# A change to a kernel

A Trainium2 kernel in raw Bass. Each change is traced through the code before it is run; then its result is given, and at the end why.

## The inputs

From the reference program:

~~~python
D_MODEL = 1024
BATCH = 1
SEQ = 512
DEPTH = 1
DEC_BATCH = 1
DEC_SEQ = 1024
PAST_LEN = 128
D_RWKV = 512
RWKV_HEAD = 64
RWKV_HEADS = D_RWKV // RWKV_HEAD
W_LORA = 32
A_LORA = 32
G_LORA = 96
GN_EPS = 64e-5
C_CONV = 512
CONV_W = 31
LN_EPS = 1e-5
N_BRANCHES = 2
N_EXPERTS = 16
D_FF_EXPERT = 1024
CAPACITY_FACTOR = 2
RMS_EPS = 1e-6
RWKV_COLS = 3 * D_RWKV + 2 * W_LORA + 2 * A_LORA + G_LORA
IN_COLS = RWKV_COLS + 2 * C_CONV + N_BRANCHES * D_MODEL
kernel_name = "hybrid_rwkv7_conformer_ec_moe_encoder"
_drawn_inputs = setup_inputs
def setup_inputs(seed: int = 0) -> dict:
    key = jax.random.key(seed)
    ks = jax.random.split(key, 32)
    L, D, E, F = DEPTH, D_MODEL, N_EXPERTS, D_FF_EXPERT
    f32 = jnp.float32
    nrm = lambda k, shape, s: jax.random.normal(k, shape, f32) * s
    return {
        "x_prompt": nrm(ks[0], (BATCH, SEQ, D), 1.0),
        "x_sample": nrm(ks[1], (DEC_BATCH, DEC_SEQ, D), 1.0),
        "norm_mix": 1.0 + nrm(ks[2], (L, D), 0.05),
        "w_in": nrm(ks[3], (L, D, IN_COLS), D ** -0.5),
        "shift_mu_prev": jax.random.uniform(ks[4], (L, RWKV_COLS), f32, 0.0, 0.5),
        "shift_mu_next": jax.random.uniform(ks[5], (L, RWKV_COLS), f32, 0.0, 0.5),
        "decay_w0": jax.random.uniform(ks[6], (L, 2, D_RWKV), f32, -5.0, -1.0),
        "decay_up": nrm(ks[7], (L, 2, W_LORA, D_RWKV), 0.1),
        "iclr_a0": nrm(ks[8], (L, 2, D_RWKV), 0.1),
        "iclr_up": nrm(ks[9], (L, 2, A_LORA, D_RWKV), 0.1),
        "gate_up": nrm(ks[10], (L, G_LORA, D_RWKV), G_LORA ** -0.5),
        "k_k": 0.85 + nrm(ks[11], (L, D_RWKV), 0.05),
        "k_a": 1.0 + nrm(ks[12], (L, D_RWKV), 0.05),
        "r_k": nrm(ks[13], (L, RWKV_HEADS, RWKV_HEAD), 0.1),
        "lnx_w": 1.0 + nrm(ks[14], (L, D_RWKV), 0.05),
        "lnx_b": nrm(ks[15], (L, D_RWKV), 0.02),
        "w_o_rwkv": nrm(ks[16], (L, D_RWKV, D), D_RWKV ** -0.5),
        "dw_kernel": nrm(ks[17], (L, CONV_W, C_CONV), CONV_W ** -0.5),
        "dw_bias": nrm(ks[18], (L, C_CONV), 0.02),
        "conv_ln_w": 1.0 + nrm(ks[19], (L, C_CONV), 0.05),
        "conv_ln_b": nrm(ks[20], (L, C_CONV), 0.02),
        "w_o_conv": nrm(ks[21], (L, C_CONV, D), C_CONV ** -0.5),
        "w_out": nrm(ks[22], (L, D, D), D ** -0.5),
        "norm_ffn": 1.0 + nrm(ks[23], (L, D), 0.05),
        "router_w": nrm(ks[24], (L, D, E), D ** -0.5),
        "router_b": nrm(ks[25], (L, E), 0.01),
        "exp_w_gate": nrm(ks[26], (L, E, D, F), D ** -0.5),
        "exp_w_up": nrm(ks[27], (L, E, D, F), D ** -0.5),
        "exp_w_down": nrm(ks[28], (L, E, F, D), F ** -0.5),
        "norm_final": 1.0 + nrm(ks[29], (D,), 0.05),
    }
def setup_inputs(seed=0):
    import zlib
    import numpy as np
    out = dict(_drawn_inputs(seed))
    spreads = {}
    factors = {'decay_up': 4.592,
     'iclr_a0': 3.725,
     'k_k': 3.644,
     'k_a': 2.898,
     'lnx_w': 3.434,
     'lnx_b': 7.835,
     'dw_bias': 4.051,
     'conv_ln_b': 5.72,
     'router_b': 25.484,
     'conv_ln_w': 3.485,
     'norm_ffn': 2.703}
    for name, (base, spread) in spreads.items():
        noise = np.random.default_rng([zlib.crc32(name.encode()), seed]).standard_normal(out[name].shape)
        drawn = base * np.exp(spread * noise) if base else spread * noise
        out[name] = __import__('jax').numpy.asarray(drawn.astype(out[name].dtype))
    for name, factor in factors.items():
        out[name] = (out[name] * factor).astype(out[name].dtype)
    return out
~~~

## The kernel

This version passes the check below. Parts that the changes do not touch are left out, as marked.

~~~python
import numpy as np
import concourse.bass as bass
from concourse import mybir
from contextlib import ExitStack
F32 = mybir.dt.float32
U32 = mybir.dt.uint32
F32R = mybir.dt.float32r
ALU = mybir.AluOpType
ACT = mybir.ActivationFunctionType
AXIS = mybir.AxisListType
P = 128
D = 1024
KD = D // P
# ... lines 14 to 29 left out
CAP = [2 * T_PROMPT // E, 2 * T_SAMPLE // E]
# ... lines 31 to 71 left out
        after = t[:, None] > t[None, :] if d == 0 else t[:, None] < t[None, :]
# ... lines 73 to 187 left out
AHEAD, RING, LEVELS = 4, 5, 2
# ... lines 189 to 243 left out
def scan_front(nc, a, g):
# ... lines 245 to 354 left out
    def invert_first(dve, ch):
        tt = nc.vector.tensor_tensor
        dve.wait_ge(e.l_g[0], 16 * 4)
        low, x = e.GB[0], e.XB[0][:, :, 1, :]
        ch.link(tt(x, low[:], mk("eye", 0, BASE * BASE).rearrange("p (r c) -> p r c", c=BASE), ALU.add))
        for q in range(BASE - 2, 0, -1):
            right = BASE - 1 - q
            part = e.outer_v[:, 0:q, 0:right]
            ch.link(tt(part, low[:, 0:q, q:q + 1].to_broadcast([P, q, right]),
# ... lines 364 to 370 left out
def project(nc, a, g, block, e):
    with ExitStack() as ctx:
# ... lines 373 to 376 left out
        w_high = [sb(f"w_high{j}", [P, KD * P], F32R) for j in range(2)]
        w_low = [sb(f"w_low{j}", [P, KD * P], F32R) for j in range(2)]
# ... lines 379 to 409 left out
        up_in, w_in, w_high_done, w_split = sem("p_up_in"), sem("p_w_in"), sem("p_w_high_done"), sem("p_w_split")
# ... lines 411 to 462 left out
        def _(sp):
            def load(t):
                if t >= 1:
                    sp.wait_ge(w_split, t)
# ... lines 467 to 549 left out
        def _(pe):
# ... lines 551 to 564 left out
            def first(t, b, k):
                c = slice(k * P, (k + 1) * P)
                nc.tensor.matmul(bank(t, b)[:], w_high[t][:, c], h_high[:, k, tok(b)],
                                 start=(k == 0), stop=False)
                nc.tensor.matmul(bank(t, b)[:], w_high[t][:, c], h_low[:, k, tok(b)], start=False, stop=False)
                return nc.tensor.matmul(bank(t, b)[:], w_low[t][:, c], h_high[:, k, tok(b)],
# ... lines 571 to 576 left out
            def product(t, k):
                c = slice(k * P, (k + 1) * P)
                for b in range(NB):
                    nc.tensor.matmul(bank(t, b)[:], w_high[t % 2][:, c], h_high[:, k, tok(b)],
                                     start=(k == 0), stop=False)
                for b in range(NB):
                    nc.tensor.matmul(bank(t, b)[:], w_high[t % 2][:, c], h_low[:, k, tok(b)],
                                     start=False, stop=False)
                for b in range(NB):
                    mm = nc.tensor.matmul(bank(t, b)[:], w_low[t % 2][:, c], h_high[:, k, tok(b)],
# ... lines 587 to 635 left out
            for b in range(NB):
                for t in range(2):
                    if b == 0:
                        pe.wait_ge(w_split, t + 1)
# ... lines 640 to 669 left out
            for t in range(2, N_TILES):
                pe.wait_ge(w_split, t + 1)
# ... lines 672 to 685 left out
        def _(pool):
            tt = nc.gpsimd.tensor_tensor
            def low(t):
                pool.wait_ge(w_high_done, t + 1)
                tt(w_low[t % 2][:], w[:], w_high[t % 2][:].bitcast(F32), ALU.subtract).then_inc(w_split, 1)
            def h_rest(b):
                for n in (1, 2):
                    pool.wait_ge(h_high_done, 4 * b + n + 1)
                    c = slice(2 * n, 2 * n + 2)
                    tt(h_low[:, c, tok(b)], x[b][:, c, :], h_high[:, c, tok(b)].bitcast(F32), ALU.subtract)\
                        .then_inc(h_low_p, 1)
            def exclusive(p):
                pool.wait_ge(v_scan, p + 1)
                tt(f0, f2, f0, ALU.subtract).then_inc(l_excl, 1)
# ... lines 700 to 711 left out
            low(0)
            h_rest(0)
            low(1)
            h_rest(1)
            h_rest(2)
            for s in range(1, N_TILES + 1):
                if s + 1 < N_TILES:
                    low(s + 1)
# ... lines 720 to 724 left out
        def _(act):
            def load(t):
                act.wait_ge(w_split, t)
                act.dma_start(w[:], a["w_in"][ORDER[t], :, :]).then_inc(w_in, 16)
            def high(t):
# ... lines 730 to 732 left out
                nc.scalar.activation(w_high[t % 2][:], w[:], ACT.Copy).then_inc(w_high_done, 1)
# ... lines 734 to 901 left out
        def _(dve):
# ... lines 903 to 909 left out
            def low(b, n):
                dve.wait_ge(h_high_done, 4 * b + n + 1)
                c = slice(2 * n, 2 * n + 2)
                tt(h_low[:, c, tok(b)], x[b][:, c, :], h_high[:, c, tok(b)].bitcast(F32), ALU.subtract)\
                    .then_inc(h_low_v, 1)
# ... lines 915 to 922 left out
            for b in range(NB):
                dve.wait_ge(rooted, b + 1)
                scale(b, range(0, 4))
                low(b, 0)
                scale(b, range(4, KD))
                low(b, 3)
            dve.wait_ge(up_split, 1)
            for r in (seg[1], seg[3]):
                tt(up_parts[r, :, :, :, :], up[r, :, :, :, :], up_parts[r, :, :, :, :].bitcast(F32), ALU.subtract)\
# ... lines 932 to 935 left out
            def rank_rest():
                r = rank_rest_rows
                for n in range(2):
                    for d in range(2):
                        dve.wait_ge(rank_high, 2 * n + d + 1)
                        tt(rank[n][d][r, :], dup[r, n, d, :], rank[n][d][r, :].bitcast(F32), ALU.subtract)\
# ... lines 942 to 1062 left out
MIX_TILES = 2 * KD
QT = BLK // P
def scan(nc, a, g, block, e):
    with ExitStack() as ctx:
# ... lines 1067 to 1460 left out
        def _(pool):
# ... lines 1462 to 1464 left out
            def invert(m, half=None):
# ... lines 1466 to 1474 left out
                low, x, scratch = GB[s][r, :, :], XB[s][r, :, 1, :], outer[r, :, :]
                ch.link(tt(x, low, eye[r, :, :], ALU.add))
                for q in range(BASE - 2, 0, -1):
                    right = BASE - 1 - q
                    part = scratch[:, 0:q, 0:right]
                    ch.link(tt(part, low[:, 0:q, q:q + 1].to_broadcast([n, q, right]),
# ... lines 1481 to 1688 left out
def mixing(nc, a, g):
    SLOTS = MIX_TILES * NB
    SEG = 2 * E
    with ExitStack() as ctx:
# ... lines 1693 to 1695 left out
        w_high = [sb(f"x_w_high{j}", [P, D], F32R) for j in range(2)]
        w_low = [sb(f"x_w_low{j}", [P, D], F32R) for j in range(2)]
# ... lines 1698 to 1705 left out
        sq = [sb(f"x_sq{i}", [P, BLK]) for i in range(CT)]
        ya, lnw, lnb = g.ya, g.lnw, g.lnb
        yb = [sb(f"x_yb{j}", [P, DR]) for j in range(2)]
        vt = [sb(f"x_vt{j}", [P, DR]) for j in range(QT)]
        x = [sb(f"x_x{j}", [P, D]) for j in range(2)]
        h = [sb(f"x_h{j}", [P, D]) for j in range(2)]
        norm = sb("x_norm", [P, D])
        sg, gup = sb("x_sg", [GLORA, BLK]), sb("x_gup", [GLORA, DR])
        small = [sb(f"x_small{j}", [P, 4, HEADS]) for j in range(QT)]
        rw, rb = sb("x_rw", [P, KD, E]), sb("x_rb", [P, E])
        lgt = sb("x_lgt", [P, BLK])
        rw_wide, add_groups = sb("x_rw_wide", [P, KD, 2 * E]), sb("x_add_groups", [P, E])
        lg, aff = sb("x_lg", [P, QT, E]), sb("x_aff", [P, QT, E])
        rs = sb("x_rs", [P, 6, QT])
        score, score_p = sb("x_score", [48, BLK]), sb("x_score_p", [48, BLK // 2])
        top, top_p = sb("x_top", [48, CAP[1]]), sb("x_top_p", [48, CAP[0]])
        place, place_p = sb("x_place", [48, CAP[1]], U32), sb("x_place_p", [48, CAP[0]], U32)
        first, first_p = sb("x_first", [48, CAP[1]]), sb("x_first_p", [48, 2 * CAP[0]])
        pick, pick_p = sb("x_pick", [48, CAP[1]]), sb("x_pick_p", [48, CAP[0]])
        diff, diff_p = sb("x_diff", [48, CAP[1]]), sb("x_diff_p", [48, CAP[0]])
        rest, rest_p = sb("x_rest", [48, CAP[1]]), sb("x_rest_p", [48, CAP[0]])
        w_in = [sem(f"x_w_in{j}") for j in range(2)]
        g_in, x0_in = [sem(f"x_g_in{j}") for j in range(3)], [sem(f"x_x0_in{j}") for j in range(3)]
        y_in, yb_in = [sem(f"x_y_in{j}") for j in range(QT)], [sem(f"x_yb_in{j}") for j in range(2)]
        sg_in, gup_in, cv_in, c_in = (sem(f"x_{n}") for n in ("sg_in", "gup_in", "cv_in", "c_in"))
        x_stored, h_stored = [sem(f"x_x_stored{j}") for j in range(2)], [sem(f"x_h_stored{j}") for j in range(2)]
        w_high_done, w_split, tiles, halves = (sem(f"x_{n}") for n in ("w_high_done", "w_split", "tiles", "halves"))
        ab_read, mixed, m_high_done, m_split, x_done = (
            sem(f"x_{n}") for n in ("ab_read", "mixed", "m_high_done", "m_split", "x_done"))
        p_sum, p_weighed, p_shifted = sem("x_p_sum"), sem("x_p_weighed"), sem("x_p_shifted")
        centred, squared, summed, rooted, normed, extra, done, gate, turned, y_high_done, y_split = (
            sem(f"x_{n}") for n in ("centred", "squared", "summed", "rooted", "normed", "extra", "done", "gate",
                                    "turned", "y_high_done", "y_split"))
        c_mean, c_centred, c_squared, c_var, c_rooted, c_normed, c_silu, c_high_done, c_split = (
            sem(f"x_c_{n}") for n in ("mean", "centred", "squared", "var", "rooted", "normed", "silu", "high_done",
                                      "split"))
        scored, lg_copied, lg_turned, x_turned, x_squared, x_copied, x_summed, x_rooted, h_done = (
            sem(f"x_{n}") for n in ("scored", "lg_copied", "lg_turned", "x_turned", "x_squared", "x_copied",
                                    "x_summed", "x_rooted", "h_done"))
        shifted, exped, weighed, aff_t, filled, picked, picked_t, kept = (
            sem(f"x_{n}") for n in ("shifted", "exped", "weighed", "aff_t", "filled", "picked", "picked_t", "kept"))
        inverted, x_scaled = sem("x_inverted"), sem("x_x_scaled")
        x_tile_squared, x_folded, x_table = sem("x_x_tile_squared"), sem("x_x_folded"), sem("x_x_table")
        junk = sb("x_junk", [P, 1])
        rw_done, dve_step = sem("x_rw_done"), sem("x_dve_step")
        tok = lambda n: slice(MIX_ORDER[n] * BLK, (MIX_ORDER[n] + 1) * BLK)
        rows = lambda n, q: slice(MIX_ORDER[n] * BLK + q * P, MIX_ORDER[n] * BLK + (q + 1) * P)
        cols = lambda q: slice(q * P, (q + 1) * P)
        heads = lambda v: v[:].rearrange("p (h c) -> p h c", c=HD)
        each = lambda v: v.unsqueeze(2).to_broadcast([P, HEADS, HD])
        gates = g.gates.rearrange("(s k p) t -> s k p t", s=2, p=P)
        ab_bank = lambda j: (g.bank[2 * (j % 2)], g.bank[2 * (j % 2) + 1])
        out_bank = lambda o: g.bank[o % 4]
        small_bank, turn_bank = g.bank[4], g.bank[6]
        gate_bank = lambda q: g.bank[(5, 7)[q % 2]]
        x_bank = g.banks[:, 5 * BLK:7 * BLK]
        score_bank = g.bank[7]
# ... lines 1763 to 1768 stand in the diff
        squares_at = lambda j: (range(j - KD - 3, j - KD - 2) if KD + 3 <= j < MIX_TILES - 1 else
                                range(4, KD - 1) if j == MIX_TILES - 1 else ())
        with nc.Block() as block:
            @block.sync
            def _(sp):
                def load_w(s):
                    if s >= 2:
                        sp.wait_ge(w_split, s - 1)
                    sp.dma_start(w[s % 2][:], a["w_mix"][s % MIX_TILES, :, :]).then_inc(w_in[s % 2], 16)
                def load_gates(i):
                    if i >= 3:
                        sp.wait_ge(m_split, i - 2)
                    n, j = divmod(i, KD)
                    sp.dma_start(ga[i % 3][:], gates[0, j, :, tok(n)]).then_inc(g_in[i % 3], 16)
                    sp.dma_start(gb[i % 3][:], gates[1, j, :, tok(n)]).then_inc(g_in[i % 3], 16)
                def load_x0(i):
                    if i >= 3:
                        sp.wait_ge(x_done, i - 2)
                    n, o = divmod(i, KD)
                    sp.dma_start(x0[i % 3][:], a["xT"][:, o, tok(n)]).then_inc(x0_in[i % 3], 16)
                def load_y(n, q):
                    sp.wait_ge(turned, later(n, q) + 1)
                    sp.dma_start(ya[q][:], g.y_dram[0, rows(n, q), :]).then_inc(y_in[q], 16)
                    sp.dma_start(vt[q][:], g.v_tok[rows(n, q), :]).then_inc(y_in[q], 16)
                def load_yb(n, q):
                    t = later(n, q)
                    if t >= 2:
                        sp.wait_ge(p_sum, t - 1)
                    sp.dma_start(yb[q % 2][:], g.y_dram[1, rows(n, q), :]).then_inc(yb_in[q % 2], 16)
                def load_sg(n):
                    if n >= 1:
                        sp.wait_ge(gate, QT * n)
                    sp.dma_start(sg[:], g.sg_dram[:, tok(n)]).then_inc(sg_in, 16)
                def load_cv(n):
                    sp.wait_ge(c_split, CT * n)
                    sp.dma_start(cv[:], g.conv_dram[:, :, tok(n)]).then_inc(cv_in, 16)
                def store_x(n, q):
                    sp.wait_ge(x_copied, QT * n + q + 1)
                    sp.dma_start(g.xacc[rows(n, q), :], x_at(n, q)).then_inc(x_stored[q % 2], 16)
                def store_h(n, q):
                    sp.wait_ge(h_done, QT * n + q + 1)
                    sp.dma_start(g.h2[rows(n, q), :], h[q % 2][:]).then_inc(h_stored[q % 2], 16)
                load_sg(0)
                sp.dma_start(gup[:], a["gate_up"]).then_inc(gup_in, 16)
                load_w(0)
                load_w(1)
                load_gates(0)
                load_gates(1)
                for s in range(SLOTS):
                    n, j = divmod(s, MIX_TILES)
                    if s + 2 < SLOTS:
                        load_w(s + 2)
                    if j < KD and KD * n + j + 2 < NB * KD:
                        load_gates(KD * n + j + 2)
                    if KD + 1 <= j < KD + 6:
                        load_x0(KD * n + j - KD + 2)
# ... lines 1825 to 1828 left out
                        store_h(n - 1, j - 2)
                    if n + 1 < NB:
                        if j == 0:
                            load_cv(n + 1)
                        if j == 3:
                            load_sg(n + 1)
                        if 1 <= j < 1 + QT:
                            load_y(n + 1, j - 1)
                        if j in (1, 2, 4, 5):
                            load_yb(n + 1, (1, 2, 4, 5).index(j))
                for q in range(QT):
                    store_x(NB - 1, q)
                for q in range(QT):
                    store_h(NB - 1, q)
                for j in range(2):
                    sp.wait_ge(x_stored[j], 16 * QT * NB // 2)
                    sp.wait_ge(h_stored[j], 16 * QT * NB // 2)
            @block.gpsimd
            def _(pool):
                tt = nc.gpsimd.tensor_tensor
                def low(s):
                    pool.wait_ge(w_high_done, s + 1)
                    tt(w_low[s % 2][:], w[s % 2][:], w_high[s % 2][:].bitcast(F32), ALU.subtract).then_inc(w_split, 1)
                def both(n, q):
                    t = later(n, q)
                    pool.wait_ge(y_in[q], 32 * n)
                    pool.wait_ge(yb_in[q % 2], 16 * (t // 2 + 1))
                    tt(ya[q][:], ya[q][:], yb[q % 2][:], ALU.add).then_inc(p_sum, 1)
                def weigh(n, q):
                    t = later(n, q)
                    pool.wait_ge(normed, t + 1)
                    tt(ya[q][:], ya[q][:], lnw[:], ALU.mult).then_inc(p_weighed, 1)
                def shift_extra(n, q):
                    pool.wait_ge(extra, later(n, q) + 1)
                    tt(vt[q][:], vt[q][:], lnb[:], ALU.add).then_inc(p_shifted, 1)
                def conv_low(n, i):
                    pool.wait_ge(c_high_done, CT * n + i + 1)
                    tt(c_low[:, i, :], cv[:, i, :], c_high[:, i, :].bitcast(F32), ALU.subtract).then_inc(c_split, 1)
                def x_norm(n, q):
                    t = QT * n + q
                    pool.wait_ge(x_copied, t + 1)
                    pool.wait_ge(inverted, QT * n + 1)
                    pool.wait_ge(h_stored[q % 2], 16 * (t // 2))
                    tt(h[q % 2][:], x_at(n, q), rs[:, 2, q:q + 1].to_broadcast([P, D]), ALU.mult).then_inc(x_scaled, 1)
                    pool.wait_ge(x_scaled, q + 1)
                    tt(h[q % 2][:], h[q % 2][:], norm[:], ALU.mult).then_inc(h_done, 1)
                def fold_square(o):
                    pool.wait_ge(x_tile_squared, o + 1)
                    if o >= 2:
                        pool.wait_ge(x_folded, o - 1)
                    tt(sq[3][:], sq[3][:], square_at(o)[:], ALU.add).then_inc(x_folded, 1)
                pool.dma_start(rw[:], a["router_w"]).then_inc(c_in, 16)
                pool.dma_start(rb[:], a["router_b"].to_broadcast([P, E])).then_inc(c_in, 16)
                pool.dma_start(norm[:], a["norms"][0:1, :].to_broadcast([P, D])).then_inc(c_in, 16)
                for i in range(CT):
                    conv_low(0, i)
                low(0)
# ... lines 1886 to 1892 stand in the diff
                            both(n + 1, j - 3)
                        if 5 <= j < 5 + QT:
                            shift_extra(n + 1, j - 5)
                        if KD + 1 <= j < KD + 1 + QT:
                            weigh(n + 1, j - KD - 1)
                    else:
                        for o in squares_at(j):
                            if o >= 1:
                                fold_square(o)
                pool.wait_ge(c_in, 48)
                for q in range(QT):
                    x_norm(NB - 1, q)
            @block.tensor
            def _(pe):
                def gate_up(n, q):
                    pe.wait_ge(sg_in, 16 * (n + 1))
                    if n == 0 and q == 0:
                        pe.wait_ge(gup_in, 16)
                    if q >= 2:
                        pe.wait_ge(done, QT * n + q - 1)
                    elif n >= 2:
                        pe.wait_ge(*((x_copied, QT * (n - 1)) if q == 0 else (filled, n - 1)))
                    elif n == 1:
                        pe.wait_ge(done, QT * n - 1 + q)
                    nc.tensor.matmul(gate_bank(q)[:], sg[:, cols(q)], gup[:], start=True, stop=True).then_inc(gate, 1)
                def turn(n, q):
                    t = QT * n + q
                    pe.wait_ge(done, t + 1)
                    if q == 0 and n >= 2:
                        pe.wait_ge(x_copied, QT * (n - 1))
                    if t >= 1:
                        pe.wait_ge(y_split, t)
                    for hp in range(HP):
                        mm = nc.tensor.transpose(turn_bank[:, cols(hp)], ya[q][:, cols(hp)], g.c("ident"))
                    mm.then_inc(turned, 1)
                def mean(n):
                    pe.wait_ge(cv_in, 16 * n)
                    if n >= 2:
                        pe.wait_ge(lg_copied, n - 1)
                    for i in range(CT):
                        mm = nc.tensor.matmul(small_bank[:], g.c("ones"), cv[:, i, :], start=(i == 0),
                                              stop=(i == CT - 1))
                    mm.then_inc(c_mean, 1)
                def var(n):
                    pe.wait_ge(c_centred, CT * n)
                    for i in range(CT):
                        pe.wait_ge(c_squared, later(n, i) + 1)
                        mm = nc.tensor.matmul(small_bank[:], g.c("ones"), sq[i][:], start=(i == 0), stop=(i == CT - 1))
                    mm.then_inc(c_var, 1)
                def logits(n, half):
                    pe.wait_ge(x_done, KD * n + 4 * half + 4)
                    if half == 0:
                        pe.wait_ge(c_rooted, min(n + 1, NB - 1))
                        if n == NB - 1:
                            pe.wait_ge(lg_copied, NB - 1)
                    for group in range(4):
# ... lines 1949 to 2001 left out
                def product(out, s, at, high, low, first, last, k):
                    c = slice(at * P, (at + 1) * P)
                    nc.tensor.matmul(out[:], w_high[s % 2][:, c], high[:, k, :], start=first, stop=False)
                    nc.tensor.matmul(out[:], w_high[s % 2][:, c], low[:, k, :], start=False, stop=False)
                    return nc.tensor.matmul(out[:], w_low[s % 2][:, c], high[:, k, :], start=False, stop=last)
                def branch_c(s, n, j):
                    pe.wait_ge(w_split, s + 1)
# ... lines 2009 to 2023 left out
                def out(s, n, o):
                    pe.wait_ge(w_split, s + 1)
# ... lines 2026 to 2050 left out
                for s in range(SLOTS):
# ... lines 2052 to 2090 left out
            def _(act):
                def high(s):
# ... lines 2093 to 2095 left out
                    nc.scalar.activation(w_high[s % 2][:], w[s % 2][:], ACT.Copy).then_inc(w_high_done, 1)
# ... lines 2097 to 2194 left out
                for s in range(SLOTS):
                    n, j = divmod(s, MIX_TILES)
                    more, back = n + 1 < NB, n >= 1
                    if s >= 1 and s + 1 < SLOTS:
                        high(s + 1)
                    if 1 <= j <= KD:
                        mix_high(n, j - 1)
                    if back:
                        if j == 1:
                            logits_out(n - 1)
                        if 1 <= j < 1 + QT:
                            x_square(n - 1, j - 1)
                            x_copy(n - 1, j - 1)
                            x_root(n - 1, j - 1)
                        if j == 5:
                            exponent(n - 1)
                    if more:
                        if j == 3:
                            conv_squares(n + 1)
                        if j == 5:
                            conv_root(n + 1)
                        if 12 <= j < 12 + QT:
                            y_top(n + 1, j - 12)
                        if KD + 1 <= j < KD + 1 + QT:
                            root(n + 1, j - KD - 1)
                        if KD <= j < KD + QT:
                            square(n + 1, j - KD)
                        if j == 7:
                            conv_silu(n + 1)
                        if j == KD + 1:
                            conv_high(n + 1)
                    else:
                        if j == KD:
                            roots_table()
                        for o in squares_at(j):
                            tile_square(o)
                n = NB - 1
                tile_square(KD - 1)
                logits_out(n)
                roots()
                exponent_table()
                end_copy(0)
                end_copy(1)
                exponent(n)
                end_copy(2)
                end_copy(3)
            @block.vector
            def _(dve):
                ch = Chain(dve, dve_step)
                tt, ts, stt = nc.vector.tensor_tensor, nc.vector.tensor_scalar, nc.vector.scalar_tensor_tensor
                def mix(n, j):
                    i = KD * n + j
                    out_a, out_b = ab_bank(j)
                    dve.wait_ge(halves, i + 1)
                    dve.wait_ge(g_in[i % 3], 32 * (i // 3 + 1))
                    ch.count(tt(gb[i % 3][:], out_b[:], gb[i % 3][:], ALU.mult))
                    dve.wait_ge(tiles, MIX_TILES * n + j + 1)
                    tt(ga[i % 3][:], out_a[:], ga[i % 3][:], ALU.mult).then_inc(ab_read, 1)
# ... lines 2253 to 2258 stand in the diff
                    tt(m_low[:, j, :], ga[i % 3][:], m_high[:, j, :].bitcast(F32), ALU.subtract).then_inc(m_split, 1)
                def add_x(n, o):
                    i = KD * n + o
                    dve.wait_ge(tiles, MIX_TILES * n + KD + o + 1)
                    dve.wait_ge(x0_in[i % 3], 16 * (i // 3 + 1))
                    if n >= 1 and o == 0:
                        dve.wait_ge(x_turned, QT * n)
                        dve.wait_ge(scored, n)
                    tt(xt[:, o, :], out_bank(o)[:], x0[i % 3][:], ALU.add).then_inc(x_done, 1)
                def centre(n, q):
                    dve.wait_ge(p_sum, later(n, q) + 1)
                    ch.link(nc.vector.tensor_reduce(small[q][:, 0, :], heads(ya[q]), AXIS.X, ALU.add))
                    stt(heads(ya[q]), each(small[q][:, 0, :]), -1.0 / HD, heads(ya[q]), ALU.mult, ALU.add)\
                        .then_inc(centred, 1)
                def variance(n, q):
                    dve.wait_ge(squared, later(n, q) + 1)
                    nc.vector.tensor_reduce(small[q][:, 1, :], heads(sq[q]), AXIS.X, ALU.add).then_inc(summed, 1)
                def normalise(n, q):
                    t = later(n, q)
                    dve.wait_ge(rooted, t + 1)
                    ch.link(nc.vector.reciprocal(small[q][:, 3, :], small[q][:, 2, :]))
                    tt(heads(ya[q]), heads(ya[q]), each(small[q][:, 3, :]), ALU.mult).then_inc(normed, 1)
                def add_bonus(n, q):
                    at = QT * MIX_ORDER[n] + q
                    dve.wait_ge(y_in[q], 32 * n)
                    tt(heads(vt[q]), heads(vt[q]), each(g.bonus[:, at, :]), ALU.mult).then_inc(extra, 1)
                def finish(n, q):
                    if n >= 1:
                        dve.wait_ge(p_weighed, later(n, q) + 1)
                        dve.wait_ge(p_shifted, later(n, q) + 1)
                        ch.link(tt(ya[q][:], ya[q][:], vt[q][:], ALU.add))
                    dve.wait_ge(gate, QT * n + q + 1)
                    tt(ya[q][:], gate_bank(q)[:], ya[q][:], ALU.mult).then_inc(done, 1)
                def y_rest(n, q):
                    dve.wait_ge(y_high_done, QT * n + q + 1)
                    tt(y_low[:, :, cols(q)], turn_bank.rearrange("p (h c) -> p h c", c=P),
                       y_high[:, :, cols(q)].bitcast(F32), ALU.subtract).then_inc(y_split, 1)
                def conv_centre(n):
                    dve.wait_ge(c_mean, n)
                    for i in range(CT):
                        stt(cv[:, i, :], small_bank[:], -1.0 / CC, cv[:, i, :], ALU.mult, ALU.add).then_inc(c_centred, 1)
                def conv_invert(n):
                    dve.wait_ge(c_rooted, n)
                    ch.link(nc.vector.reciprocal(cinv[:], cinv[:]))
                def conv_normalise(n, lo, hi):
                    for i in range(lo, hi):
                        tt(cv[:, i, :], cv[:, i, :], cinv[:], ALU.mult).then_inc(c_normed, 1)
                def conv_low(n, i):
                    dve.wait_ge(c_high_done, CT * n + i + 1)
                    tt(c_low[:, i, :], cv[:, i, :], c_high[:, i, :].bitcast(F32), ALU.subtract).then_inc(c_split, 1)
                def inverts():
                    t = QT * (NB - 1) + 1
                    dve.wait_ge(x_summed, 1)
                    ch.link(nc.vector.tensor_copy(rs[:, 0, :], sum_bank[:, 0:QT]))
                    dve.wait_ge(x_summed, 2)
                    tt(rs[:, 0, :], last_bank[:, 0:QT], rs[:, 0, :], ALU.add).then_inc(x_squared, 1)
                    dve.wait_ge(x_rooted, t)
# ... lines 2316 to 2326 left out
                def soften(n):
# ... lines 2328 to 2333 left out
                    tt(lg[:], lg[:], per(3), ALU.subtract).then_inc(shifted, 1)
# ... lines 2335 to 2340 left out
                    dve.wait_ge(aff_t, n + 1)
                    if n < NB - 1:
                        ins = nc.vector.tensor_copy((score[tail, :], score[lead, :])[n], score_bank[0:E, :])
                    else:
                        half = BLK // 2
                        nc.vector.tensor_copy(score_p[lead, :], score_bank[0:E, 0:half])
                        ins = nc.vector.tensor_copy(score_p[tail, :], score_bank[0:E, half:BLK])
                    ins.then_inc(filled, 1)
                def pick_eight(values, best, where, r, m):
                    c = slice(8 * m, 8 * m + 8)
                    ch.link(nc.vector.max(best[r, c], values[r, :]))
                    ch.link(nc.vector.max_index(where[r, c], best[r, c], values[r, :]))
                    ch.link(nc.vector.match_replace(values[r, :], best[r, c], values[r, :], -1.0))
                def join(best, where, first, pick, rest, diff, here, far, width):
                    back = slice(None, None, -1)
                    slots = where.shape[1]
                    twice = lambda v: v.unsqueeze(1).to_broadcast([E, first.shape[1] // slots, slots])
                    places = first[here, :].rearrange("p (x c) -> p x c", c=slots)
                    ch.link(nc.vector.tensor_copy(first[pairs, 0:slots], where[pairs, :]))
                    ch.link(nc.vector.tensor_copy(rest[here, :], best[far, :]))
                    ch.link(tt(pick[here, :], best[here, :], rest[here, back], ALU.is_ge))
                    ch.link(tt(best[here, :], best[here, :], rest[here, back], ALU.max))
                    ch.link(nc.vector.tensor_copy(rest[here, :], first[far, 0:slots]))
                    ch.link(stt(diff[here, :], rest[here, back], float(width), first[here, 0:slots], ALU.add, ALU.subtract))
                    ch.link(tt(diff[here, :], diff[here, :], pick[here, :], ALU.mult))
                    stt(places, twice(rest[here, back]), float(width), twice(diff[here, :]), ALU.add, ALU.subtract)\
                        .then_inc(picked, 1)
                def keep(n):
                    dve.wait_ge(picked_t, 2 - n)
                    r = slice(0, CAP[n])
                    if n == 0:
                        ts(g.pair[:], score_bank[:, E:2 * E], 2.0, g.c("pair_sum", HD, 1), ALU.mult, ALU.add)
                    nc.vector.tensor_copy(g.gate[r, n, :], score_bank[r, 0:E])
                    ts(g.index[r, n, :], score_bank[r, E:2 * E], float(T_PROMPT * n), None, ALU.add).then_inc(kept, 1)
                pairs, lead, tail = slice(0, 48), slice(0, E), slice(SEG, SEG + E)
                dve.wait_ge(g.s_const, 32)
                finish(0, 0)
                finish(0, 1)
                for q in range(2, QT):
                    y_rest(0, q - 2)
                    finish(0, q)
                y_rest(0, 2)
                y_rest(0, 3)
                dve.wait_ge(c_in, 48)
                ch.link(nc.vector.memset(rw_wide[:], 0.0))
                tt(rw_wide[:, :, 0:E], rw[:], g.vec[:, VEC["norm_ffn"][0]:VEC["norm_ffn"][0] + KD].unsqueeze(2)
                   .to_broadcast([P, KD, E]), ALU.mult).then_inc(rw_done, 1)
                nc.vector.tensor_reduce(add_groups[:], g.c("ident").rearrange("p (g e) -> p e g", g=4)[:, 0:E, :], AXIS.X,
                                        ALU.add).then_inc(rw_done, 1)
                nc.vector.memset(score[:], -1.0)
                ch.link(nc.vector.memset(score_p[:], -1.0))
                for s in range(SLOTS):
                    n, j = divmod(s, MIX_TILES)
                    more, back = n + 1 < NB, n >= 1
                    if j == 0 and back:
                        add_x(n - 1, KD - 1)
                    elif 1 <= j <= KD:
# ... lines 2398 to 2403 stand in the diff
                        if 1 <= j < 1 + QT:
                            x_invert(n - 1, j - 1)
                            x_norm(n - 1, j - 1)
                        if j == 4:
                            soften(n - 1)
                        if j == 5:
                            weights(n - 1)
                        if j == 7:
                            fill(n - 1)
                    if more:
                        if j == 3:
                            conv_centre(n + 1)
                        if j == 5:
                            conv_invert(n + 1)
                        if j in (6, 7):
                            conv_normalise(n + 1, 2 * (j - 6), 2 * (j - 6) + 2)
                        if 4 <= j < 4 + QT:
                            add_bonus(n + 1, j - 4)
                        at = j - KD
                        if 4 <= at < 4 + QT:
                            y_rest(n + 1, at - 4)
                        if 1 <= at <= QT:
                            variance(n + 1, at - 1)
                        if 0 <= at < QT:
                            centre(n + 1, at)
                        if 1 <= at <= QT:
                            normalise(n + 1, at - 1)
                        if 2 <= at < 2 + QT:
                            finish(n + 1, at - 2)
                        if at in (6, 7):
                            for i in range(2):
                                conv_low(n + 1, 2 * (at - 6) + i)
                    elif j >= KD:
                        rounds = range(3 * (j - KD), min(3 * (j - KD) + 3, CAP[1] // 8))
                        dve.wait_ge(filled, n)
                        for m in rounds:
                            pick_eight(score, top, place, pairs, m)
                        if j == MIX_TILES - 2:
                            join(top, place, first, pick, rest, diff, tail, lead, BLK)
                        if j == MIX_TILES - 1:
                            keep(1)
                n = NB - 1
                add_x(n, KD - 1)
                inverts()
                soften(n)
                weights(n)
                fill(n)
                dve.wait_ge(filled, NB)
                for m in range(CAP[0] // 8):
                    pick_eight(score_p, top_p, place_p, pairs, m)
                join(top_p, place_p, first_p, pick_p, rest_p, diff_p, lead, tail, BLK // 2)
                keep(0)
                dve.wait_ge(kept, 2)
def experts(nc, a, g):
    SLOTS = CAP[0] + CAP[1]
    UNITS, RING = 12, 6
    with ExitStack() as ctx:
# ... lines 2461 to 2463 left out
        w_high = [sb(f"e_w_high{n}", [P, 2048], F32R) for n in range(RING)]
        w_low = [sb(f"e_w_low{n}", [P, 2048], F32R) for n in range(RING)]
# ... lines 2466 to 2468 left out
        xt = sb("e_xt", [P, KD, 2, SLOTS], F32R)
        hid_parts = sb("e_hid_parts", [P, KD, 2 * SLOTS], F32R)
        fold = sb("e_fold", [CAP[0], D])
        hid = [sb(f"e_hid{j}", [P, SLOTS]) for j in range(2)]
        sums = [sb(f"e_sums{j}", [P, 2, SLOTS]) for j in range(2)]
        act_ = [sb(f"e_act{j}", [P, SLOTS]) for j in range(2)]
# ... lines 2475 to 2483 left out
        w_high_done, w_split = sem("e_w_high_done"), sem("e_w_split")
# ... lines 2485 to 2500 left out
        with nc.Block() as block:
            @block.sync
            def _(sp):
                def load(e):
                    for n in range(UNITS):
                        if not isinstance(e, int) or n >= RING:
                            apart(sp, g, w_split, e * UNITS + (n - RING + 1))
# ... lines 2508 to 2513 left out
                for t in range(NT):
                    if t % 2 == 0:
                        sp.wait_ge(w_split, LAST * UNITS + RING + t // 2 + 1)
# ... lines 2517 to 2555 left out
            def _(pe):
# ... lines 2557 to 2560 left out
                def turn(e, q):
# ... lines 2562 to 2565 left out
                    for half in range(2):
                        k, at = q + half * KD // 2, half * SLOTS
                        nc.tensor.transpose(g.bank[4 + q][:, at:at + CAP[1]], xe[1][:, k * P:(k + 1) * P],
                                            g.c("ident"))
                    both = g.bank[4 + q][:, 0:2 * SLOTS].rearrange("p (x c) -> p x c", x=2)[:, :, CAP[1]:SLOTS]
                    nc.tensor.transpose(both, tokens_p[:, q * P:(q + 1) * P], g.c("ident")).then_inc(turned, 1)
                def feed(e):
                    for f in range(FT):
                        u = 2 * (f // 2)
                        if f % 2 == 0:
                            apart(pe, g, w_split, e * UNITS + (u + 2))
# ... lines 2577 to 2582 left out
                        for side in range(2):
# ... lines 2584 to 2586 left out
                            for k in range(KD):
                                wide = (out[:, 0:2 * SLOTS], c(w_high[n], k),
                                        xt[:, k, :, :].rearrange("p s c -> p (s c)"))
                                narrow = (out[:, 0:SLOTS], c(w_low[n], k), xt[:, k, 0, :])
# ... lines 2591 to 2597 left out
                def down(e, f):
                    if f == 0:
                        apart(pe, g, scaled, e * 4)
                    if f % 2 == 0:
                        apart(pe, g, w_split, e * UNITS + (8 + f // 2 + 1))
# ... lines 2603 to 2605 left out
                    for half in range(2):
                        product(g.bank[2 + half][:], (hid_parts[:, f, 0:CAP[1]], hid_parts[:, f, SLOTS + CAP[0]:2 * SLOTS]),
                                (w_high[u][:, at[half]], w_low[u][:, at[half]]), f == 0, f == FT - 1)
                    both = hid_parts[:, f, CAP[1]:SLOTS + CAP[0]]
                    for half in range(2):
                        nc.tensor.matmul(g.bank[half][:], both, w_high[u][:, at[half]], start=(f == 0), stop=False)
                        mm = nc.tensor.matmul(g.bank[half][:], both, w_low[u][:, at[half]], start=False,
# ... lines 2613 to 2630 left out
            def _(act):
                def weights_high(e, n):
# ... lines 2633 to 2639 left out
                    nc.scalar.activation(w_high[n % RING][:], w[n % RING][:], ACT.Copy).then_inc(w_high_done, 1)
                def hidden_high(e, f):
                    act.wait_ge(hid_done, e * FT + (f + 1))
                    nc.scalar.activation(hid_parts[:, f, 0:SLOTS], hid[f % 2][:], ACT.Copy).then_inc(hid_high_done, 1)
                def tokens_high(e, q):
                    act.wait_ge(turned, e * 4 + (q + 1))
                    nc.scalar.activation(xt[:, q::KD // 2, 0, :],
                                         g.bank[4 + q][:, 0:2 * SLOTS].rearrange("p (k c) -> p k c", k=2),
# ... lines 2648 to 2672 left out
                def expert(e, more=True):
                    for f in range(FT):
                        act.wait_ge(up_done, e * FT + (f + 1))
                        act.wait_ge(hid_done, e * FT + (f - 1 if f >= 2 else 0))
                        for side in range(2):
                            nc.scalar.activation(sums[f % 2][:, side, :],
                                                 g.bank[4 + 2 * (f % 2) + side][:, SLOTS:2 * SLOTS], ACT.Copy)\
# ... lines 2680 to 2719 left out
            def _(dve):
# ... lines 2721 to 2725 left out
                def weights_low(e, n):
                    dve.wait_ge(w_high_done, e * UNITS + (n + 1))
                    tt(w_low[n % RING][:], w[n % RING][:], w_high[n % RING][:].bitcast(F32), ALU.subtract)\
                      .then_inc(w_split, 1)
                def hidden_low(e, f):
                    dve.wait_ge(hid_high_done, e * FT + (f + 1))
                    for lo, hi, to in ((0, CAP[1], SLOTS + CAP[0]), (CAP[1], SLOTS, SLOTS)):
                        ins = tt(hid_parts[:, f, to:to + hi - lo], hid[f % 2][:, lo:hi],
                                 hid_parts[:, f, lo:hi].bitcast(F32), ALU.subtract)
                    ins.then_inc(hid_split, 1)
                def tokens_low(e, q):
                    dve.wait_ge(x_high, e * 4 + (q + 1))
                    part = lambda low: xt[:, q::KD // 2, low, :]
                    tt(part(1), g.bank[4 + q][:, 0:2 * SLOTS].rearrange("p (k c) -> p k c", k=2),
                       part(0).bitcast(F32), ALU.subtract)\
# ... lines 2741 to 2803 left out
                def expert(e, more=True):
                    if more:
                        rows(e + 1)
                    for f in range(FT):
                        for side in range(2):
                            dve.wait_ge(copied, e * 2 * FT + (2 * f + side + 1))
                            half = sums[f % 2][:, side, :]
                            ins = tt(half, g.bank[4 + 2 * (f % 2) + side][:, 0:SLOTS], half, ALU.add)
# ... lines 2812 to 2931 left out
~~~

## The check

Each version is built for the chip and then run in the instruction-level simulator with its race detector on. The run must end, and the outputs must be finite and agree with the reference within bounds. A version can fail by a data race, a semaphore race, a deadlock, NaN or inf, wrong values, a read of memory that it has not written, or a refusal by the build. The simulator fills memory that was never written with NaN and refuses most reads of bytes that still belong to an earlier tile.

## Change 1, to the kernel above

~~~diff
--- before.py
+++ after.py
@@ -1763,6 +1763,7 @@
         spare = cv[:].rearrange("p i t -> p (i t)")
         x_at = lambda n, q: x[q % 2][:] if n < NB - 1 or q < 2 else spare[:, (q - 2) * D:(q - 1) * D]
         later = lambda n, q: QT * (n - 1) + q
+        by_pool = lambda s: s >= SLOTS - KD + 1
         end_bank = lambda q: g.banks[:, (q % 2) * 2 * BLK:(q % 2 + 1) * 2 * BLK]
         sum_bank, last_bank = g.bank[5], g.bank[6]
         square_at = lambda o: sq[3] if o == 0 else sq[(o - 1) % 3]
@@ -1886,7 +1887,7 @@
                 low(1)
                 for s in range(SLOTS):
                     n, j = divmod(s, MIX_TILES)
-                    if s >= 1 and s + 1 < SLOTS:
+                    if s + 1 < SLOTS and by_pool(s + 1):
                         low(s + 1)
                     if n + 1 < NB:
                         if 3 <= j < 3 + QT:
@@ -2253,6 +2254,9 @@
                     ch.wait()
                     dve.wait_ge(ab_read, i + 1)
                     tt(ga[i % 3][:], ga[i % 3][:], gb[i % 3][:], ALU.add).then_inc(mixed, 1)
+                def low(s):
+                    dve.wait_ge(w_high_done, s + 1)
+                    tt(w_low[s % 2][:], w[s % 2][:], w_high[s % 2][:].bitcast(F32), ALU.subtract).then_inc(w_split, 1)
                 def mix_low(n, j):
                     i = KD * n + j
                     dve.wait_ge(m_high_done, i + 1)
@@ -2398,6 +2402,8 @@
                         mix(n, j - 1)
                     elif j > KD:
                         add_x(n, j - KD - 1)
+                    if s >= 1 and s + 1 < SLOTS and not by_pool(s + 1):
+                        low(s + 1)
                     if 1 <= j <= KD:
                         mix_low(n, j - 1)
                     if back:
~~~

### Trace

1. The hunks, in order.
 - `by_pool = lambda s: s >= SLOTS - KD + 1`: a new predicate over slots.
 - Pool loop: the guard `s >= 1` becomes `by_pool(s + 1)`, so Pool keeps `low(0)`, `low(1)` and the last KD-1 = 7 slots.
 - Vector gains `low(s)`: it waits on `w_high_done`, reads `w[s % 2]` and `w_high[s % 2]`, writes `w_low[s % 2]`, and increments `w_split`.
 - Vector loop: `low(s + 1)` is called after `mix` or `add_x` and before `mix_low`, for s >= 1 and slots not by Pool.

2. Is each slot split exactly once? Pool does 0 and 1. Vector starts at s = 1 with slot 2 and ends with slot SLOTS-8. Pool resumes at slot SLOTS-7, when s = SLOTS-8 (last n, j = 8), and ends at SLOTS-1. On Pool, s = 0 gives slot 1, which is not by Pool. The total is SLOTS increments, as before.

3. Is the new operation legal? It is a tensor_tensor over SBUF tensors, the F32R operand read as F32, the same form as `mix_low`. The skill page on VectorE gives tensor_tensor two SBUF inputs. All three tensors are [P, D] and start at partition 0, so no quadrants differ.

4. Can Vector's new wait close a cycle? At s, `low(s + 1)` needs `w_high_done` >= s+2, which comes from scalar `high(s + 1)`, the first item of scalar trip s. At a middle trip j = 5, scalar's j = 4 work needs `mixed` for tile 3, which Vector issues at its own j = 4. At j = 9, `root` needs `variance`, but that comes after `high` on scalar and after `low` on Vector. The load of slot s+1 waits for `w_split` >= s, that is `low(s - 1)`, two Vector trips back. On the printed lines no cycle forms.

5. Does `w_low` get overwritten early? Slot s reuses the buffer of slot s-2. Before `low(s + 1)`, Vector's `mix` or `add_x` waits for `tiles` of slot s-1, the former reader of that buffer. This holds, for instance `tiles >= MIX_TILES * n + j` at slot j-1.

6. Pool loses its `w_high_done` waits for the middle slots. Its other work carries its own: `both` waits on `y_in` and `yb_in`, `weigh` on `normed`, `shift_extra` on `extra`. Nothing printed leaned on the removed ones.

7. `w_split` now has two incrementing engines. Its readers are counts: `load_w` waits s-1, and `branch_c` and `out` wait s+1. Before, one engine made the increments in slot order. Is the order forced at the first handover? Vector `low(2)` needs `high(2)` and `mix(0, 0)`, hence `tiles` >= 1. The load of slot 2 needs only `w_split` >= 1, that is `low(0)`. Nothing printed makes Pool's `low(1)` finish first, unless the left-out PE loop issues `branch_c` for slot 1 before finishing tile 0. That point stays open.

8. The second handover, with slot A = SLOTS-8 (j = 8, Vector) and B = SLOTS-7 (j = 9, Pool). Vector issues `low(A)` in trip j = 7 after `mix(n, 6)`. Pool's `low(B)` waits only for `w_high_done` >= B+1, so for scalar `high(B)` at j = 8.
 - What precedes it on scalar? `high(A)` and `mix_high(n, 6)`. The latter needs `mixed` from `mix(n, 6)`, which stands before `low(A)` on Vector.
 - The load of B waits for `w_split` >= B-1 = A, which covers slots 0 to A-1, not A.
 - Reuse of `w_high[B % 2]` needs slot B-2 = A-1 finished, again not A. Slot A-1 is the last branch slot; slot A is an `out` slot whose `w_split` wait comes afterwards.
 So both lows may be in flight, and no printed wait in `low(B)` names Vector's `low(A)`.

9. The consequence: PE `out` at A waits for `w_split` >= A+1, and the count can be reached by Pool's increment for B while Vector still writes `w_low[A % 2]`. The load of slot A+2 uses the same threshold and could overwrite `w[A % 2]` while Vector reads it. The wait can be met by different increments. Scalar's `high` waits (2093 to 2095) are left out; only a wait reaching slot A itself would close this, and double buffering does not call for one.

10. Elsewhere the kernel keeps separate counts for its two engines, `h_low_p` and `h_low_v`; `c_split` is shared, but far apart. Weighing: counts, operands and progress hold. The unordered increments of `w_split` at the handovers are the fault found, with a possible data race only behind it. The forecast is a semaphore race.

Verdict before the run: it fails with a semaphore race (chance of passing: 17 in 100).

### Result

The version failed with a semaphore race.

~~~text
SemaphoreRace: Pool (I-16138) increments semaphore 125:x_w_split from 41 to 42 and is not ordered after SP (I-16023)'s wait for it >= 41, which can be met by DVE (I-18927) (incremented it to 41) and also by this update: on hardware the wait may pass after either.
~~~

## Trying a fix

Step 8 found this: slot A is 40, whose DVE split makes `w_split` 41; slot B is 41, whose Pool split makes 42; SP's wait for 41 is `load_w(42)`. Each handover, step 7's open one included, must wait for the previous split.

~~~diff
--- before.py
+++ after.py
@@ -1889,4 +1889,5 @@
                     n, j = divmod(s, MIX_TILES)
                     if s + 1 < SLOTS and by_pool(s + 1):
+                        pool.wait_ge(w_split, s + 1)
                         low(s + 1)
                     if n + 1 < NB:
@@ -2404,4 +2405,5 @@
                         add_x(n, j - KD - 1)
                     if s >= 1 and s + 1 < SLOTS and not by_pool(s + 1):
+                        dve.wait_ge(w_split, s + 1)
                         low(s + 1)
                     if 1 <= j <= KD:
~~~

Pool's increment to 42 now follows DVE's to 41, and DVE's to 3 follows Pool's to 2, so every increment comes after those that an earlier wait counted. The other added waits are met by the same engine's previous split. No total changes. The new risk is a cycle, but DVE's `low(40)` needs no Pool work after trip 39 on the printed lines. Left-out scalar and PE waits, or a hidden later race, remain possible. Chance of passing: 86 in 100.

The patched version passed the check.

The run confirms order at the second handover, though not on a chip. The patch cures the fault but over-orders: past each handover the added wait makes an engine finish its previous split before the next, although the kernel before the change passed without such a wait on Pool. "Each handover, step 7's open one included, must wait" is too strong: the message shows only the second, and Vector's hunk, resting on the left-out PE loop, was never run alone.

## Why change 1 failed

For a wait for at least a count, an increment that the wait did not count is safe if ordered after the wait or after the increments it counted. Pool's increment to 42 was ordered after neither SP's wait for 41 nor DVE's increment to 41. Before the change, one queue made every increment in slot order.

A chip is exposed too: the Trainium skill's architecture page says engines run in parallel and synchronise only through semaphores. Had Pool finished first, the load could overwrite `w[0]` under Vector's read (not run).

The trace in hindsight. Steps 8 and 9 decided it: the handover and the load of slot A+2 that they name are the increments and the wait of the message. Step 9 left open whether the omitted scalar waits (2093 to 2095) reach slot A; the result shows that they do not order it. On step 7's doubt about `low(1)` and `low(2)`: the patched version adds a wait there, so its pass does not tell whether a left-out line already ordered it. Step 9's second fault, the possible overwrite of `w[A % 2]`, hangs on the same missing order and is gone in the patched version.

To carry over. When the increments of one counting semaphore are divided between two engines, check for each wait that every increment it does not count is ordered after the wait or after the increments it counts. At a handover the order of one queue no longer gives this, and a threshold counts increments without knowing who made them.
